# A change to a kernel

A Trainium2 kernel in raw Bass. Each change is traced through the code before it is run; then its result is given, and at the end why.

## The inputs

From the reference program:

~~~python
D_MODEL = 1024
BATCH = 1
SEQ = 256
DEPTH = 2
CTX_LEN = 256
GRID_W = 64
D_MIX = D_MODEL
DIFF_HEADS = 4
DIFF_HEAD_DIM = 32
DIFF_V_DIM = 2 * DIFF_HEAD_DIM
DIFF_WIDTH = DIFF_HEADS * DIFF_V_DIM
HGRN_HEADS = 4
HGRN_K = 128
HGRN_V = 128
HGRN_WIDTH = HGRN_HEADS * HGRN_V
HGRN_CHUNK = 32
SWA_Q_HEADS = 4
SWA_KV_HEADS = 2
SWA_GROUP = SWA_Q_HEADS // SWA_KV_HEADS
SWA_HEAD_DIM = 64
SWA_WIDTH = SWA_Q_HEADS * SWA_HEAD_DIM
WINDOW = 128
Q_BLOCK = 128
D_FF = 2816
N_EXPERTS = 8
TOP_K = 2
ROPE_BASE = 10000.0
NORM_EPS = 1e-6
IN_SIZES = (DIFF_WIDTH,) * 3 + (HGRN_WIDTH,) * 5 + (SWA_WIDTH, SWA_KV_HEADS * SWA_HEAD_DIM, SWA_KV_HEADS * SWA_HEAD_DIM)
D_IN = sum(IN_SIZES)
N_DENSE = (DEPTH + 1) // 2
N_MOE = DEPTH // 2
F32 = jnp.float32
kernel_name = 'hymba_style_diffusion_hybrid_trunk'
_drawn_inputs = setup_inputs
def setup_inputs(seed: int = 0) -> dict:
    key = jax.random.key(seed)
    ks = jax.random.split(key, 24)
    nrm = lambda k, shape, s: jax.random.normal(k, shape, F32) * s
    gain = lambda k, shape: 1.0 + 0.02 * jax.random.normal(k, shape, F32)
    return {
        'x': nrm(ks[0], (BATCH, SEQ, D_MODEL), 1.0),
        'c': nrm(ks[1], (BATCH, D_MODEL), 1.0),
        'ctx': nrm(ks[2], (BATCH, CTX_LEN, D_MODEL), 1.0),
        'c_ctx': nrm(ks[3], (D_MODEL,), 1.0),
        'ada_w': nrm(ks[4], (DEPTH, D_MODEL, 6 * D_MODEL), 0.5 * D_MODEL ** -0.5),
        'ada_b': nrm(ks[5], (DEPTH, 6 * D_MODEL), 0.02),
        'norm_mix_g': gain(ks[6], (DEPTH, D_MODEL)),
        'norm_ffn_g': gain(ks[7], (DEPTH, D_MODEL)),
        'w_in': nrm(ks[8], (DEPTH, D_MODEL, D_IN), D_MODEL ** -0.5),
        'w_out': nrm(ks[9], (DEPTH, D_MIX, D_MODEL), D_MIX ** -0.5),
        'diff_qk_norm_g': gain(ks[10], (DEPTH, 2, DIFF_HEAD_DIM)),
        'diff_lambda': nrm(ks[11], (DEPTH, 4, DIFF_HEAD_DIM), 0.1),
        'diff_subln_g': gain(ks[12], (DEPTH, DIFF_V_DIM)),
        'hgrn_lb_logits': nrm(ks[13], (2, DEPTH, HGRN_WIDTH), 0.5),
        'hgrn_norm_g': gain(ks[14], (DEPTH, HGRN_V)),
        'swa_qk_norm_g': gain(ks[15], (DEPTH, 2, SWA_HEAD_DIM)),
        'swa_sink': nrm(ks[16], (DEPTH, SWA_Q_HEADS), 0.5),
        'ffn_w1': nrm(ks[17], (N_DENSE, D_MODEL, D_FF), D_MODEL ** -0.5),
        'ffn_w3': nrm(ks[18], (N_DENSE, D_MODEL, D_FF), D_MODEL ** -0.5),
        'ffn_w2': nrm(ks[19], (N_DENSE, D_FF, D_MODEL), D_FF ** -0.5),
        'moe_router': nrm(ks[20], (N_MOE, D_MODEL, N_EXPERTS), D_MODEL ** -0.5),
        'moe_w1': nrm(ks[21], (N_MOE, N_EXPERTS, D_MODEL, D_FF), D_MODEL ** -0.5),
        'moe_w3': nrm(ks[22], (N_MOE, N_EXPERTS, D_MODEL, D_FF), D_MODEL ** -0.5),
        'moe_w2': nrm(ks[23], (N_MOE, N_EXPERTS, D_FF, D_MODEL), D_FF ** -0.5),
    }
def setup_inputs(seed=0):
    import zlib
    import numpy as np
    out = dict(_drawn_inputs(seed))
    spreads = {}
    factors = {'norm_mix_g': 6.389,
     'norm_ffn_g': 3.872,
     'diff_qk_norm_g': 8.0,
     'diff_lambda': 2.712,
     'diff_subln_g': 50.52,
     'hgrn_lb_logits': 8.0,
     'hgrn_norm_g': 6.904,
     'swa_qk_norm_g': 8.0,
     'swa_sink': 8.0}
    for name, (base, spread) in spreads.items():
        noise = np.random.default_rng([zlib.crc32(name.encode()), seed]).standard_normal(out[name].shape)
        drawn = base * np.exp(spread * noise) if base else spread * noise
        out[name] = jnp.asarray(drawn.astype(out[name].dtype))
    for name, factor in factors.items():
        out[name] = (out[name] * factor).astype(out[name].dtype)
    return out
~~~

## The kernel

This version passes the check below. Parts that the changes do not touch are left out, as marked.

~~~python
from contextlib import ExitStack
import math
import numpy as np
import concourse.bass as bass
import concourse.mybir as mybir
F32 = mybir.dt.float32
U8 = mybir.dt.uint8
BF16 = mybir.dt.bfloat16
I32 = mybir.dt.int32
ALU = mybir.AluOpType
ACT = mybir.ActivationFunctionType
AX = mybir.AxisListType
P = 128
D = 1024
KC = D // P
NT = 4
CTX_TILES, LAT_TILES = (0, 1), (2, 3)
DEPTH = 2
D_IN = 3840
D_FF = 2816
FC = D_FF // P
# ... lines 22 to 24 left out
WINDOW = 128
NH = 4
# ... lines 27 to 35 stand in the diff
    k = np.zeros((P, K_ALL), np.float32)
    def put(name, a):
        a = np.asarray(a, np.float32)
        k[:a.shape[0], K_AT[name]:K_AT[name] + a.shape[1]] = a
# ... lines 40 to 46 left out
    for dim, kc, ks in ((32, K_C32, K_S32), (64, K_C64, K_S64)):
# ... lines 48 to 50 left out
        for half, pos in enumerate((row, col)):
# ... lines 52 to 57 left out
        put(ks, s.reshape(2, P, dim).transpose(1, 0, 2).reshape(P, 2 * dim))
    swa = np.zeros((P, 2, P), np.float32)
    for b in range(2):
# ... lines 61 to 71 stand in the diff
    for n, m in enumerate(LEVELS):
        same = s // (2 * m) == t // (2 * m)
# ... lines 74 to 76 left out
def bc(ap, axis, n):
    ap = ap.unsqueeze(axis)
    shape = list(ap.shape)
    shape[axis] = n
    return ap.to_broadcast(shape)
def trunk(nc, t):
    ctx = ExitStack()
    with ctx:
        def sb(name, shape, dt=F32):
            return ctx.enter_context(nc.sbuf_tensor(name, shape, dt))
        sems = {}
        def S(name):
            if name not in sems:
                sems[name] = ctx.enter_context(nc.semaphore(name))
            return sems[name]
        X = sb("X", [P, NT, D])
        GATE = sb("GATE", [P, 2, 2, D])
        K = sb("K", [P, K_ALL])
# ... lines 95 to 101 stand in the diff
        QKG = sb("QKG", [P, DEPTH, 2, 32])
        SUBG = sb("SUBG", [P, DEPTH, 64])
        HNG = sb("HNG", [P, DEPTH, 128])
        SQKG = sb("SQKG", [P, DEPTH, 2, 64])
        SINK = sb("SINK", [P, DEPTH, NH])
        NSINK = sb("NSINK", [P, DEPTH, NH])
        LBL = sb("LBL", [P, 2, DEPTH, NH])
        LBT = sb("LBT", [P, 6, 2, NH])
# ... lines 110 to 116 stand in the diff
        def kc(name, w=None):
            return K[:, K_AT[name]:K_AT[name] + (w or K_WIDTH[name])]
        ident = kc(K_ID)
        def A(at, *shape):
            n = int(np.prod(shape))
            a = int(at * 256)
            v = ARENA[:, a:a + n]
            names = "abcde"[:len(shape)]
            if len(shape) == 1:
                return v
            return v.rearrange(f"p ({' '.join(names)}) -> p {' '.join(names)}", **dict(zip(names[1:], shape[1:])))
        ST = [A(0, NH, 512), A(8, NH, 512)]
# ... lines 129 to 135 left out
        V = A(72, NT, 512)
        G = A(80, NT, 512)
        AQK = A(88, NT, 512)
        AV = A(96, NT, 256)
        CQKV = A(100, NT, 512)
# ... lines 141 to 147 left out
        EX = A(24, 4, 2, 512)
        AT = A(40, 2, 512)
# ... lines 150 to 160 stand in the diff
            return v[:, 0], v[:, 1]
        ACTH, ACTL = parts(16, 44, FC, 512)
        HTH, HTL = parts(113, 16, KC, 512)
        MTH, MTL = parts(0, 16, KC, 512)
        WSPLIT = [parts(61 + 16 * i, 16, KC, 512) for i in range(2)]
        HSPLIT = [parts(145 + 8 * i, 8, KC // 2, 512) for i in range(2)]
# ... lines 167 to 173 stand in the diff
            "s_kt": 6, "s_kd": 6, "s_kv": 6, "s_st": 6 * NH, "s_o": NT, "t_tp": 7,
            "a_msk": 2 * 2 * NH, "o_gated": 2 * NT,
# ... lines 176 to 179 left out
        for step in ("s", "mx", "nb", "exp", "r", "ratio", "p", "pt", "at", "pv", "o"):
# ... lines 181 to 190 stand in the diff
        def rows_of(v):
            return v.rearrange("p k n -> p (k n)").rearrange("p (c n) -> p c n", n=D)
        def item(key, place, pieces, used, split=False, part=lambda v: v):
# ... lines 194 to 200 stand in the diff
                free[b] = used
            if split:
                kind = "H" if place[0] == "H" else "W"
                users = slot_users[kind]
                hi, lo = (HSPLIT if kind == "H" else WSPLIT)[len(users) % 2]
                it["number"] = len(slot_users["H"]) + len(slot_users["W"]) + 1
                it["hi"], it["lo"] = part(hi), part(lo)
                it["slot_free"] = users[-2] if len(users) >= 2 else None
                for b in BLOCKS[place]:
                    free[b] = ("split_lo", it["number"])
                if kind == "H":
                    free[2 + len(users) % 2] = used
                users.append(used)
        def cols(w, a, n):
            return w.rearrange("(k p) n -> p k n", p=P)[:, :, a:a + n]
        def proj_units(L):
            out = []
            lat = LAT_TILES if L == DEPTH - 1 else range(NT)
            for key, kind, c0, w, eng in (
# ... lines 220 to 222 left out
                    ("bg", "N", C_BG, 512, "act"), ("av", "N", C_AV, 256, "dve")):
# ... lines 224 to 231 stand in the diff
        FFN_ITEMS += [("w2", n) for n in range(6)]
        SPLIT_ITEMS = [key for key in FFN_ITEMS if key[0] != "ada"]
        FFN_LOADS = [SPLIT_ITEMS[0], ("ada", 1, 0), SPLIT_ITEMS[1]]
        for j in range(1, 12):
            FFN_LOADS += [SPLIT_ITEMS[j + 1], ("ada", 1, j)]
# ... lines 237 to 244 stand in the diff
                last = max(i for i, u in enumerate(units) if u[0] == key)
                if key == "c":
                    pieces = [(slice(64 * n, 64 * n + 64), cols(t["w_in"][L], C_C + 64 * h, 64))
                              for n, h in enumerate((0, 2, 1, 3))]
                    pieces.append((slice(256, 512), cols(t["w_in"][L], C_C + 256, 256)))
# ... lines 250 to 255 stand in the diff
                    item(("out", L, h, half), f"H{half}",
                         [(slice(0, 512), cols(t["w_out"][L], 512 * h, 512)[:, 4 * half:4 * half + 4, :])],
                         ("out_half", 2 * L + h + 1) if half == 0 else ("out_mm", since(L, "out_mm") + n_out * (h + 1)),
                         split=True)
            if L == 0:
                for key in FFN_LOADS:
                    n = key[-1]
                    place = {"w1": "R0", "w3": "R0", "ada": "R1", "w2": f"R{n % 2}"}[key[0]]
                    if key[0] == "ada":
                        ada_item(1, n, place)
                    elif key[0] == "w2":
                        rows = min(4 * P, D_FF - 4 * P * n)
                        src = t["ffn_w2"][0][4 * P * n:4 * P * n + rows, :].rearrange("(c p) n -> p c n", p=P)
                        item(key, place, [(None, src)], ("ffn_y_mm", n + 1), split=True,
                             part=lambda v, r=rows // P: v[:, 0:2 * r, :])
# ... lines 271 to 275 left out
        def raw_full(eng, key):
            it = items[key]
            eng.wait_ge(S(f"ring_full_{it['place']}"), it["full"])
            return it["raw"]
        def act_split(act, key):
# ... lines 281 to 283 left out
            act.activation(it["hi"], raw, ACT.Copy).then_inc(S("split_hi"), 1)
# ... lines 285 to 292 left out
        def gate(L, which, r):
            return GATE[:, which, r, :] if L == 0 else GATE[:, 0, 1 - which, :]
        ENG = ("pe", "act", "dve", "pool")
        stage_count = {e: 0 for e in ENG}
        def stage_end(eng, me):
            eng.drain().then_inc(S(f"{me}_stage_done"), 1)
            stage_count[me] += 1
            for other in ENG:
                if other != me:
                    eng.wait_ge(S(f"{other}_stage_done"), stage_count[me])
        def rng(L):
            return (0, 1) if L < DEPTH - 1 else (1,)
# ... lines 305 to 381 stand in the diff
                act.wait_ge(S(n + "tp"), KC * v + k + 1)
                for r in sorted({x // 2 for x in tt}):
                    act.activation(HT[:, k, 256 * r:256 * r + 256], B(k % 4)[:, 256 * r:256 * r + 256], ACT.Identity,
                                   bias=MT[:, L, 3 * which, k, r:r + 1],
                                   scale=MT[:, L, 3 * which + 1, k, r:r + 1]).then_inc(S(n + "ht_act"), 1)
        def pool_norm(pool, L, which):
# ... lines 388 to 393 stand in the diff
        def dve_norm(dve, L, which):
            n, tt, v = "norm_", norm_tiles(L, which), 2 * L + which
# ... lines 396 to 401 stand in the diff
                dve.wait_ge(S(n + "tp"), KC * v + k + 1)
                for r in sorted({x // 2 for x in tt}):
                    dve.tensor_scalar(HT[:, k, 256 * r:256 * r + 256], B(k % 4)[:, 256 * r:256 * r + 256],
                                      MT[:, L, 3 * which + 1, k, r:r + 1], MT[:, L, 3 * which, k, r:r + 1],
                                      ALU.mult, ALU.add).then_inc(S(n + "ht_dve"), 1)
        def pe_norm(pe, L, which):
            n, tt, v = "norm_", norm_tiles(L, which), 2 * L + which
# ... lines 409 to 414 stand in the diff
                    mm = pe.transpose(B(k % 4)[:, P * x:P * x + P], XN[:, x, P * k:P * k + P], ident)
                mm.then_inc(S(n + "tp"), 1)
        def proj_places(L):
            seen = {"act": 0, "dve": 0}
# ... lines 419 to 433 stand in the diff
                    else:
                        mm = pe.matmul(B(bank)[:, 0:w], HT[:, k, P * u:P * u + P], slot[:, k, 0:w],
                                       start=k == 0, stop=k == KC - 1)
# ... lines 437 to 442 stand in the diff
                if key == "bq":
                    act.activation(Q[:, u, :], B(bank), ACT.Silu).then_inc(S("proj_act"), 1)
                elif key == "bg":
                    act.activation(G[:, u, :], B(bank), ACT.Silu).then_inc(S("proj_act"), 1)
                else:
                    d = 0 if key == "bff" else 1
                    act.activation(FG[d][:, u, :], B(bank), ACT.Sigmoid)
                    act.activation(KE[d][:, u, :], B(bank), ACT.Sigmoid, scale=-1.0).then_inc(S("proj_act"), 1)
        def dve_proj(dve, L, keys):
            dst = {"aqk": AQK, "c": CQKV, "bi": V, "av": AV}
# ... lines 453 to 458 stand in the diff
            n = "qk_"
# ... lines 460 to 465 left out
            dve.tensor_reduce(STAT[:, 0, 0:64], TMP.rearrange("p a (g d) -> p (a g) d", d=32), AX.X, ALU.add).then_inc(S(n + "ss"), 1)
            dve.tensor_reduce(STAT[:, 0, 64:88].rearrange("p (a g) -> p a g", g=6),
                              TMP2[:, :, 0:384].rearrange("p a (g d) -> p a g d", d=64), AX.X, ALU.add).then_inc(S(n + "ss"), 1)
            dve.wait_ge(S(n + "rstd"), since(L, n + "rstd") + 2)
            dve.tensor_tensor(a3, a3, bc(STAT[:, 2, 0:64], 2, 32), ALU.mult).then_inc(S(n + "x"), 1)
            for x in range(NT):
                v = CQKV[:, x, 0:384].rearrange("p (g d) -> p g d", d=64)
                dve.tensor_tensor(v, v, bc(STAT[:, 2, 64 + 6 * x:70 + 6 * x], 2, 64), ALU.mult).then_inc(S(n + "x"), 1)
# ... lines 474 to 482 left out
        def pool_qk(pool, L):
            n = "qk_"
            pool.wait_ge(S(n + "ss"), since(L, n + "ss") + 2)
            pool.tensor_scalar(STAT[:, 1, 0:64], STAT[:, 0, 0:64], 1.0 / 32, EPS, ALU.mult, ALU.add).then_inc(S(n + "ms"), 1)
            pool.tensor_scalar(STAT[:, 1, 64:88], STAT[:, 0, 64:88], 1.0 / 64, EPS, ALU.mult, ALU.add).then_inc(S(n + "ms"), 1)
            pool.wait_ge(S(n + "ms"), since(L, n + "ms") + 2)
            pool.tensor_tensor(STAT[:, 2, 0:64], STAT[:, 1, 0:64], NEGH[:, :], ALU.pow).then_inc(S(n + "rstd"), 1)
            pool.tensor_tensor(STAT[:, 2, 64:88], STAT[:, 1, 64:88], NEGH[:, 0:24], ALU.pow).then_inc(S(n + "rstd"), 1)
            pool.wait_ge(S(n + "gained"), since(L, n + "gained") + 4)
            for x in LAT_TILES:
                for src, dim, g, kcos, ksin in ((AQK[:, x, :], 32, 16, K_C32, K_S32),
# ... lines 494 to 499 left out
                    turned = TMP2[:, x, 0:w].rearrange("p (g h b f) -> p g h b f", h=2, b=2, f=nf)
                    halves = src.rearrange("p (g h b f) -> p g h b f", h=2, b=2, f=nf)
                    sh = s.rearrange("p (h b f) -> p h b f", h=2, b=2)
                    for b in range(2):
                        pool.tensor_tensor(turned[:, :, :, b, :], halves[:, :, :, 1 - b, :],
                                           bc(sh[:, :, b, :], 1, g), ALU.mult).then_inc(S(n + "turned"), 1)
                    pool.tensor_tensor(TMP[:, x, 0:w].rearrange("p (g d) -> p g d", d=dim), v, bc(c, 1, g),
                                       ALU.mult).then_inc(S(n + "turned"), 1)
# ... lines 508 to 557 left out
        def dve_take(dve, L, d, n_level):
# ... lines 559 to 562 left out
            if n_level < 0:
                for h in range(NH):
                    src = B(4 * d + h)[:, a:].rearrange("p (x t) -> p x t", t=P)
                    dst = ST[d][:, h, a:].rearrange("p (x t) -> p x t", t=P)
                    ins = dve.tensor_tensor(dst, src, bc(ident, 1, nt), ALU.mult)
            else:
                for h in range(NH):
                    src = B(4 * d + h)[:, a:].rearrange("p (x t) -> p x t", t=P)
                    dst = ST[d][:, h, a:].rearrange("p (x t) -> p x t", t=P)
                    dve.wait_ge(S(n + "taken"), since(L, n + "taken") + n_level + 1)
                    ins = dve.copy_predicated(dst, bc(M8[:, d, n_level, :], 1, nt), src)
# ... lines 574 to 786 left out
        def dve_att(dve, L):
            n, us = "a_", units(L)
            for s in range(len(us) + 4):
                if s < len(us):
                    kind, h, x = us[s]
# ... lines 792 to 799 left out
                    else:
                        src = B(2 * (s % 2))[:, 0:nk]
                        if x in LAT_TILES:
# ... lines 803 to 806 left out
                            dst = MSK[:, w % 2, :]
# ... lines 808 to 816 left out
                            src = dst
# ... lines 818 to 821 left out
                if 1 <= s <= len(us):
                    u = s - 1
                    kind, h, x = us[u]
# ... lines 825 to 841 left out
                if s >= 4:
                    u = s - 4
                    kind, h, x = us[u]
# ... lines 845 to 872 left out
        def act_out(act, L):
# ... lines 874 to 876 left out
            for k in range(KC):
                act.wait_ge(S(n + "tp"), KC * L + k + 1)
                act.activation(MTH[:, k, a:], B(k % 4)[:, a:], ACT.Copy).then_inc(S(n + "mt_hi"), 1)
            for half in range(2):
                act_split(act, ("out", L, 1, half))
        def dve_out(dve, L):
# ... lines 883 to 892 left out
            for h in range(2):
                for j, x in enumerate(ts):
# ... lines 895 to 898 left out
                    c = slice(512 * h, 512 * h + 512)
                    dve.tensor_tensor(YT[:, i % 2, :], B(i), gate(L, 0, x // 2)[:, c], ALU.mult).then_inc(S(n + "gated"), 1)
# ... lines 901 to 915 stand in the diff
                            pe.wait_ge(S("ffn_lo"), FC - 2 if c == 0 else c + 1)
                        for x in range(NT):
                            for n, (a, w) in enumerate(((ACTH, hi), (ACTH, lo), (ACTL, hi))):
                                for h in range(2):
                                    at = D * (c - 4 * key[1]) + 512 * h
# ... lines 921 to 923 left out
                else:
# ... lines 925 to 927 left out
                    for c in range(FT[key[1]][1] // P):
# ... lines 929 to 931 left out
                        for w in (hi, lo):
                            if c == 0 and w is lo:
                                pe.wait_ge(S("split_lo"), number)
                            for k in range(KC):
                                if i == 0 and key[0] == "w1" and w is hi:
                                    pe.wait_ge(S("in_lo"), k + 1)
                                for x in (HTH, HTL) if w is hi else (HTH,):
                                    mm = pe.matmul(B(b0 + i % 3), w[:, k, P * c:P * c + P], x[:, k, :],
# ... lines 940 to 948 stand in the diff
                act.activation(HTH[:, k, :], HT[:, k, :], ACT.Copy).then_inc(S("in_hi"), 1)
            for key in FFN_ITEMS:
# ... lines 951 to 957 stand in the diff
                            act.wait_ge(S("ffn_u_mm"), i + 1)
                            if i >= 4:
                                act.wait_ge(S("ffn_lo"), i - 3)
                            act.activation(UT[:, i % 4, :], B(i % 3), ACT.Silu).then_inc(S("ffn_u"), 1)
                        else:
                            act.wait_ge(S("ffn_act"), i + 1)
                            act.activation(ACTH[:, i, :], UT[:, i % 4, :], ACT.Copy).then_inc(S("ffn_hi"), 1)
        def dve_ffn(dve):
# ... lines 966 to 968 left out
            pending = None
            for key in FFN_ITEMS:
# ... lines 971 to 983 stand in the diff
                        for i in chunks:
# ... lines 985 to 1006 left out
        UA = A(132, D_FF)
# ... lines 1008 to 1043 left out
        def dve_route(dve):
            step = [0]
            def then(ins):
                step[0] += 1
                ins.then_inc(S("r_step"), 1)
                dve.wait_ge(S("r_step"), step[0])
# ... lines 1050 to 1310 left out
        def dve_moe_last(dve):
            for j in range(4):
                v = Y[:, j // 2, 512 * (j % 2):512 * (j % 2) + 512]
                dve.tensor_tensor(v, B(4 + j), v, ALU.add).then_inc(S("y_added"), 1)
            dve.wait_ge(S("y_added"), 4)
        def dve_last(dve):
# ... lines 1317 to 1327 stand in the diff
                 (SUBG[:, :, :], t["diff_subln_g"].partition_broadcast(P)),
# ... lines 1329 to 1331 left out
        for L in range(DEPTH):
# ... lines 1333 to 1337 left out
        def dve_setup(dve):
            step = [0]
            def then(ins):
# ... lines 1341 to 1347 stand in the diff
            l0, l1 = LBL[:, :, 0, :], LBL[:, :, 1, :]
            then(dve.tensor_tensor(LBT[:, 0, :, :], l0, l1, ALU.max))
            then(dve.tensor_tensor(LBT[:, 1, :, :], l0, LBT[:, 0, :, :], ALU.subtract))
            dve.tensor_tensor(LBT[:, 2, :, :], l1, LBT[:, 0, :, :], ALU.subtract).then_inc(S("lb_ready"), 1)
            for L in range(DEPTH):
                for j in range(2):
                    then(dve.tensor_tensor(LAMV[:, L, 2 * j, :], LAMV[:, L, 2 * j, :], LAMV[:, L, 2 * j + 1, :], ALU.mult))
                    then(dve.tensor_reduce(LAM[:, L, j:j + 1], LAMV[:, L, 2 * j, :], AX.X, ALU.add))
            dve.sem_inc(S("lam_ready"), 1)
            dve.wait_ge(S("setup_exp"), 1)
            then(dve.tensor_tensor(LBT[:, 3, :, :], LBT[:, 1, :, :], LBT[:, 2, :, :], ALU.add))
            then(dve.reciprocal(LBT[:, 3, :, :], LBT[:, 3, :, :]))
            then(dve.tensor_tensor(LBT[:, 1, :, :], LBT[:, 1, :, :], LBT[:, 3, :, :], ALU.mult))
            then(dve.tensor_tensor(LBT[:, 2, :, :], LBT[:, 2, :, :], LBT[:, 3, :, :], ALU.mult))
            then(dve.tensor_tensor(LBT[:, 2, :, :], LBT[:, 2, :, :], LBT[:, 1, :, :], ALU.add))
            then(dve.tensor_tensor(LBT[:, 4, :, :], LBT[:, 2, :, :], LBT[:, 1, :, :], ALU.subtract))
            then(dve.tensor_scalar(LBT[:, 5, :, :], LBT[:, 4, :, :], -1.0, 1.0, ALU.mult, ALU.add))
            for L in range(DEPTH):
# ... lines 1366 to 1390 stand in the diff
                for dst, src in it["loads"]:
                    sp.dma_start(dst, src).then_inc(S(f"ring_full_{it['place']}"), 16)
            sp_moe(sp)
            sp.wait_ge(S("x_done"), 1)
            sp.dma_start(t["out"][0].rearrange("(a p) n -> p a n", p=P), X[:, 2:4, :]).then_inc(S("stored"), 16)
# ... lines 1396 to 1404 stand in the diff
                    if stage:
# ... lines 1406 to 1418 left out
            stage_end(pe, "pe")
            pe_moe_last(pe)
# ... lines 1421 to 1430 stand in the diff
                    if stage:
# ... lines 1432 to 1441 left out
            act_moe(act)
            stage_end(act, "act")
# ... lines 1444 to 1451 stand in the diff
                    if stage:
# ... lines 1453 to 1455 left out
                stage_end(pool, "pool")
            for _ in range(3):
# ... lines 1458 to 1467 stand in the diff
                dve_mix_in(dve, L)
                stage_end(dve, "dve")
# ... lines 1470 to 1499 left out
def kernel(**inputs):
# ... lines 1501 to 1504 left out
    k, masks = constants()
# ... lines 1506 to 1513 left out
~~~

## The check

Each version is built for the chip and then run in the instruction-level simulator with its race detector on. The run must end, and the outputs must be finite and agree with the reference within bounds. A version can fail by a data race, a semaphore race, a deadlock, NaN or inf, wrong values, a read of memory that it has not written, or a refusal by the build. The simulator fills memory that was never written with NaN and refuses most reads of bytes that still belong to an earlier tile.

## Change 1, to the kernel above

~~~diff
--- before.py
+++ after.py
@@ -27,9 +27,9 @@
 C_AQK, C_AV, C_BQ, C_BI, C_BFF, C_BFB, C_BG, C_C = 0, 512, 768, 1280, 1792, 2304, 2816, 3328
 LEVELS = [1, 2, 4, 8, 16, 32, 64]
 FT = [(0, 512), (512, 512), (1024, 512), (1536, 512), (2048, 512), (2560, 256)]
-K_ID, K_TRI, K_ONE, K_IOTA, K_C32, K_S32, K_C64, K_S64, K_SWA, K_REV, K_SELT, K_E12 = range(12)
+K_ID, K_TRI, K_ONE, K_IOTA, K_C32, K_S32, K_C64, K_S64, K_SWA, K_REV, K_SELT, K_E12, K_SEL8 = range(13)
 K_WIDTH = {K_ID: 128, K_TRI: 128, K_ONE: 128, K_IOTA: 128, K_C32: 64, K_S32: 64, K_C64: 128,
-           K_S64: 128, K_SWA: 256, K_REV: 16, K_SELT: 256, K_E12: 24}
+           K_S64: 128, K_SWA: 256, K_REV: 16, K_SELT: 256, K_E12: 24, K_SEL8: 8}
 K_AT = {k: sum(K_WIDTH[j] for j in range(k)) for k in K_WIDTH}
 K_ALL = sum(K_WIDTH.values())
 def constants():
@@ -61,11 +61,14 @@
         swa[:, b] = np.where(np.abs((b * P + i)[:, None] - ((1 - b) * P + i)[None, :]) <= WINDOW, 0.0, -1e30)
     put(K_SWA, swa.reshape(P, -1))
     put(K_REV, np.broadcast_to(np.tile(8.0 - np.arange(8), 2), (P, 16)))
-    sel = np.zeros((2, 2, P))
-    sel[0, 0] = sel[1, 1] = 1
-    put(K_SELT, sel.reshape(2, -1))
-    e12 = np.zeros((12, 12, 2))
-    e12[np.arange(12), np.arange(12)] = 1
+    sel, sel8, e12 = np.zeros((P, 2, P)), np.zeros((P, 8)), np.zeros((12, 12, 2))
+    for r in range(2):
+        for g in range(4):
+            sel[32 * g + r, r] = 1
+            sel8[32 * g + r, 2 * g + r] = 1
+        e12[np.arange(12), np.arange(12), r] = 1
+    put(K_SELT, sel.reshape(P, -1))
+    put(K_SEL8, sel8)
     put(K_E12, e12.reshape(12, -1))
     m8 = np.zeros((P, 2, len(LEVELS), P), np.float32)
     s, t = i[:, None], i[None, :]
@@ -95,7 +98,7 @@
         M8 = sb("M8", [P, 2, len(LEVELS), P], U8)
         ARENA = sb("ARENA", [P, 161 * 256])
         MT = sb("MT", [P, DEPTH, 6, KC, 2])
-        SC = sb("SC", [P, KC, 2])
+        SC = sb("SC", [P, KC, 32])
         CIN = sb("CIN", [P, KC, 2])
         GMIX = sb("GMIX", [P, DEPTH, KC])
         GFFN = sb("GFFN", [P, DEPTH, KC])
@@ -110,7 +113,7 @@
         LAM = sb("LAM", [P, DEPTH, 6])
         ROUT = sb("ROUT", [P, KC, N_EXP])
         NEGH = sb("NEGH", [P, 64])
-        STAT = sb("STAT", [P, 4, 96])
+        STAT = sb("STAT", [P, 3, 96])
         PS = ctx.enter_context(nc.psum_tensor("PS", [P, 8, 512], F32))
         def B(i):
             return PS[:, i, :]
@@ -150,11 +153,11 @@
         MSK = A(44, 2, 512)
         OT = A(48, NT, 512)
         AST = A(56, 6, 32, 2)
-        LAMV = A(0, DEPTH, 4, 32)
+        LAMV = A(68, DEPTH, 4, 32)
         MASKF = A(60, 2 * len(LEVELS) * P)
         YT = A(24, 2, 512)
-        ADAB = A(101, 512)
-        MROW = A(103, 2, 512)
+        ADAB = [A(124, 512), A(101, 512)]
+        MROW = [A(126, 512), A(103, 512)]
         def parts(at, kib, *shape):
             v = ARENA[:, 256 * at:256 * (at + kib)].bitcast(BF16).rearrange(
                 "p (h a b) -> p h a b", h=2, b=shape[-1])
@@ -167,7 +170,6 @@
         UT = A(93, 4, 512)
         FTMP = A(61, 8, 512)
         in_layer0 = {
-            "adab_loaded": 16, "ada_mm": 12, "ada_row": 12, "ada_spread": 12, "ada_cp": 12,
             "proj_mm": 8 * NT, "proj_act": 4 * NT, "proj_dve": 4 * NT,
             "qk_sq": 2, "qk_ss": 2, "qk_ms": 2, "qk_rstd": 2, "qk_x": 1 + NT, "qk_gained": 4, "qk_turned": 12,
             "qk_rotated": 4,
@@ -181,10 +183,11 @@
             in_layer0["a_" + step] = 2 * NH * NT
         def since(L, name):
             return L * in_layer0[name]
-        RAW_AT = {"R0": A(129, KC, 512), "R1": A(145, KC, 512), "E0": A(0, KC, 512), "E1": A(16, KC, 512),
+        RAW_AT = {"R0": A(129, KC, 512), "R1": A(145, KC, 512), "E0": A(40, KC, 512), "E1": A(72, KC, 512),
+                  "E2": A(24, KC, 512),
                   "H0": A(129, KC // 2, 512), "H1": A(137, KC // 2, 512)}
-        BLOCKS = {"R0": (0, 1), "R1": (2, 3), "E0": (4,), "E1": (5,), "H0": (0,), "H1": (1,)}
-        free = {}
+        BLOCKS = {"R0": (0, 1), "R1": (2, 3), "E0": (4,), "E1": (5,), "E2": (6,), "H0": (0,), "H1": (1,)}
+        free = {6: ("norm_tp", KC)}
         loads = {place: 0 for place in RAW_AT}
         slot_users = {"W": [], "H": []}
         items = {}
@@ -194,7 +197,8 @@
             loads[place] += 16 * len(pieces)
             it = dict(place=place, full=loads[place], raw=part(RAW_AT[place]),
                       place_free=sorted({free[b] for b in BLOCKS[place] if b in free}),
-                      loads=[(RAW_AT[place][:, :, where] if where else rows_of(part(RAW_AT[place])), src)
+                      loads=[(ada_view(RAW_AT[place]) if where == "ada" else
+                              RAW_AT[place][:, :, where] if where else rows_of(part(RAW_AT[place])), src)
                              for where, src in pieces])
             items[key] = it
             for b in BLOCKS[place]:
@@ -224,8 +228,12 @@
                 for u in (lat if key == "bg" else range(4)):
                     out.append((key, u, kind, c0, w, eng))
             return out
+        def ada_view(v):
+            return v.rearrange("p k n -> p (k n)").rearrange("p (k n) -> p k n", n=2048)
         def ada_item(L, j, place):
-            item(("ada", L, j), place, [(slice(0, 512), cols(t["ada_w"][L], 512 * j, 512))], ("ada_mm", 12 * L + j + 1))
+            i, kk = divmod(j, 4)
+            src = t["ada_w"][L].rearrange("(k p) n -> p k n", p=P)[:, 2 * kk:2 * kk + 2, 2048 * i:2048 * i + 2048]
+            item(("ada", L, j), place, [("ada", src)], ("ada_mm", 12 * L + j + 1))
         FFN_ITEMS = []
         for n in range(len(FT)):
             FFN_ITEMS += [("w1", n), ("ada", 1, 2 * n), ("w3", n), ("ada", 1, 2 * n + 1)]
@@ -237,8 +245,8 @@
         FFN_LOADS += SPLIT_ITEMS[13:]
         for L in range(DEPTH):
             if L == 0:
-                for j in range(12):
-                    ada_item(0, j, ("R0", "R1", "E0", "E1")[j % 4])
+                for j in range(4):
+                    ada_item(0, j, ("R0", "R1", "E0", "E1")[j])
             units = proj_units(L)
             for g, key in enumerate(dict.fromkeys(u[0] for u in units)):
                 c0, w = next((u[3], u[4]) for u in units if u[0] == key)
@@ -250,6 +258,9 @@
                 else:
                     pieces = [(slice(0, w), cols(t["w_in"][L], c0, w))]
                 item((key, L), f"R{g % 2}", pieces, ("proj_mm", since(L, "proj_mm") + last + 1))
+                if L == 0 and 1 <= g < 5:
+                    for j in (2 * g + 2, 2 * g + 3):
+                        ada_item(0, j, ("E2", "E1")[j % 2])
             n_out = NT if L == 0 else 2
             for h in range(2):
                 for half in range(2):
@@ -305,77 +316,92 @@
         def tiles(L):
             return range(NT) if L < DEPTH - 1 else LAT_TILES
         block = ctx.enter_context(nc.Block())
-        def ada_banks(L, j):
-            return (j % 2, 2) if L == 0 else (6, 7)
+        ADA_ACC = 7
+        def ada_steps(L, i):
+            turned = [("turned", 0, 0)]
+            if i == 0:
+                return turned
+            return turned + [("gate", 2 * (i - 1) + half, r) for half in range(2) for r in rng(L)]
+        def ada_bank(L, i):
+            return 7 if (L, i) in ((0, 1), (0, 2)) else 6
+        ada_first, count = {}, 0
+        for L in range(DEPTH):
+            for i in range(3):
+                ada_first[L, i] = count
+                count += len(ada_steps(L, i))
+        def ada_end(L, i):
+            return ada_first[L, i] + len(ada_steps(L, i))
         def pe_ada_mm(pe, L, j):
-            w = raw_full(pe, ("ada", L, j))
-            if j == 0:
-                pe.wait_ge(S("adab_loaded"), 16 * (L + 1))
-            if j >= 2 - L:
-                pe.wait_ge(S("ada_row"), 12 * L + j - 1 + L)
-            ps = B(ada_banks(L, j)[0])[0:2, :]
-            e12 = K[0:12, K_AT[K_E12] + 2 * j:K_AT[K_E12] + 2 * j + 2]
-            pe.matmul(ps, e12, ADAB[0:12, :], start=True, stop=False)
-            for k in range(KC):
-                mm = pe.matmul(ps, SC[:, k, :], w[:, k, :], start=False, stop=k == KC - 1)
+            i, kk = divmod(j, 4)
+            w = ada_view(raw_full(pe, ("ada", L, j)))
+            ps = B(ADA_ACC)
+            if kk == 0:
+                if 3 * L + i >= 1:
+                    pe.wait_ge(S("ada_row"), 3 * L + i)
+                if (L, i) in ((0, 2), (1, 0)):
+                    pe.wait_ge(S("ada_cp"), ada_first[L, i])
+            for n in range(2):
+                for g in range(4):
+                    mm = pe.matmul(ps[32 * g:32 * g + 32, :], SC[:, 2 * kk + n, :], w[:, n, 512 * g:512 * g + 512],
+                                   start=kk == 0 and n == 0, stop=False)
+            if kk == 3:
+                if i == 0:
+                    pe.wait_ge(S("adab_loaded"), 16 * (L + 1))
+                for g in range(4):
+                    at = K_AT[K_E12] + 2 * (4 * i + g)
+                    mm = pe.matmul(ps[32 * g:32 * g + 2, :], K[0:12, at:at + 2], ADAB[L][0:12, :], start=False, stop=True)
             mm.then_inc(S("ada_mm"), 1)
-        def pe_ada_spread(pe, L, j):
-            pe.wait_ge(S("ada_row"), 12 * L + j + 1)
-            if j >= 1:
-                pe.wait_ge(S("ada_cp"), 12 * L + j)
-            b = ada_banks(L, j)[1]
-            if j // 2 in (2, 5):
-                for r in rng(L):
-                    sel = K[0:2, K_AT[K_SELT] + P * r:K_AT[K_SELT] + P * r + P]
-                    mm = pe.matmul(B(b + r * (1 - L)), sel, MROW[0:2, j % 2, :], start=True, stop=True)
+        def act_ada_row(act, L, i):
+            act.wait_ge(S("ada_mm"), 12 * L + 4 * i + 4)
+            if 3 * L + i >= 1:
+                act.wait_ge(S("ada_spread"), ada_first[L, i])
+            act.activation(MROW[L], B(ADA_ACC), ACT.Copy).then_inc(S("ada_row"), 1)
+        def pe_ada_spread(pe, L, i, step):
+            kind, g, r = ada_steps(L, i)[step]
+            n, b = ada_first[L, i] + step, ada_bank(L, i)
+            if step == 0:
+                pe.wait_ge(S("ada_row"), 3 * L + i + 1)
+            if n >= 1:
+                pe.wait_ge(S("ada_cp"), n)
+            if kind == "turned":
+                for c in range(4):
+                    mm = pe.matmul(B(b)[:, 8 * c:8 * c + 8], MROW[L][:, P * c:P * c + P], kc(K_SEL8), start=True, stop=True)
             else:
-                for c in range(4):
-                    mm = pe.matmul(B(b)[:, 2 * c:2 * c + 2], MROW[0:2, j % 2, P * c:P * c + P],
-                                   ident[0:2, 0:2], start=True, stop=True)
+                rows = slice(32 * g, 32 * g + 2)
+                sel = K[rows, K_AT[K_SELT] + P * r:K_AT[K_SELT] + P * r + P]
+                mm = pe.matmul(B(b), sel, MROW[L][rows, :], start=True, stop=True)
             mm.then_inc(S("ada_spread"), 1)
-        def act_ada_row(act, L, j):
-            act.wait_ge(S("ada_mm"), 12 * L + j + 1)
-            if j >= 2:
-                act.wait_ge(S("ada_spread"), 12 * L + j - 1)
-            act.activation(MROW[0:2, j % 2, :], B(ada_banks(L, j)[0])[0:2, :], ACT.Copy).then_inc(S("ada_row"), 1)
-        def dve_ada_cp(dve, L, j):
-            m, half = j // 2, j % 2
-            c = slice(512 * half, 512 * half + 512)
-            b = ada_banks(L, j)[1]
-            dve.wait_ge(S("ada_spread"), 12 * L + j + 1)
-            if m in (2, 5) and L == 0:
-                dve.tensor_copy(GATE[:, m // 3, :, c], PS[:, b:b + 2, :]).then_inc(S("ada_cp"), 1)
-            elif m in (2, 5):
-                dve.tensor_copy(gate(L, m // 3, 1)[:, c], B(b)).then_inc(S("ada_cp"), 1)
-            else:
-                dve.tensor_copy(MT[:, L, m, 4 * half:4 * half + 4, :],
-                                B(b)[:, 0:8].rearrange("p (c r) -> p c r", r=2)).then_inc(S("ada_cp"), 1)
-        def dve_ada_gain(dve, L):
-            dve.wait_ge(S("ada_cp"), 12 * L + 12)
-            for m, g in ((1, GMIX), (4, GFFN)):
-                dve.scalar_tensor_tensor(out=MT[:, L, m, :, :], in0=MT[:, L, m, :, :], scalar=1.0,
-                                         in1=bc(g[:, L, :], 2, 2), op0=ALU.add, op1=ALU.mult)
-        def pe_ada(pe):
-            for j in range(13):
-                if j < 12:
-                    pe_ada_mm(pe, 0, j)
-                if j >= 1:
-                    pe_ada_spread(pe, 0, j - 1)
-        def act_ada(act):
-            for j in range(12):
-                act_ada_row(act, 0, j)
-        def dve_ada(dve):
-            for j in range(12):
-                dve_ada_cp(dve, 0, j)
-            dve_ada_gain(dve, 0)
+        def dve_ada_cp(dve, L, i, step):
+            kind, g, r = ada_steps(L, i)[step]
+            b = ada_bank(L, i)
+            dve.wait_ge(S("ada_spread"), ada_first[L, i] + step + 1)
+            if kind == "gate":
+                half = g % 2
+                dve.tensor_copy(gate(L, i - 1, r)[:, 512 * half:512 * half + 512], B(b)).then_inc(S("ada_cp"), 1)
+                return
+            src = B(b)[:, 0:32].rearrange("p (c m h r) -> p m h c r", c=4, m=2, h=2)
+            for m in {0: (0, 1), 1: (3,), 2: (4,)}[i]:
+                ins = dve.tensor_copy(MT[:, L, m, :, :].rearrange("p (h c) r -> p h c r", h=2), src[:, m % 2])
+            ins.then_inc(S("ada_cp"), 1)
+        def dve_ada_gain(dve, L, m):
+            g = {1: GMIX, 4: GFFN}[m]
+            dve.wait_ge(S("ada_cp"), ada_first[L, 0 if m == 1 else 2] + 1)
+            dve.scalar_tensor_tensor(out=MT[:, L, m, :, :], in0=MT[:, L, m, :, :], scalar=1.0, in1=bc(g[:, L, :], 2, 2),
+                                     op0=ALU.add, op1=ALU.mult).then_inc(S("ada_gained"), 1)
         def norm_tiles(L, which):
             return list(range(NT)) if which == 0 else list(tiles(L))
         def act_norm(act, L, which):
             n, tt, v = "norm_", norm_tiles(L, which), 2 * L + which
             for x in tt:
+                if v == 0 and x % 2 == 0:
+                    act.wait_ge(S("ctx_loaded" if x == 0 else "x_loaded"), 16)
                 act.activation(A(0, D), X[:, x, :], ACT.Square,
                                accum_out=STAT[:, 0, x:x + 1]).then_inc(S(n + "ss"), 1)
                 act.wait_ge(S(n + "ss"), 4 * v + tt.index(x) + 1)
+            if v == 0:
+                act_setup(act)
+                act_ada_row(act, 0, 0)
+                act.wait_ge(S("ada_gained"), 1)
             if v == 1:
                 act_split(act, SPLIT_ITEMS[0])
             for k in range(1, KC, 2):
@@ -388,6 +414,8 @@
             n, tt, v = "norm_", norm_tiles(L, which), 2 * L + which
             a, b = tt[0], tt[-1] + 1
             pool.wait_ge(S(n + "ss"), 4 * v + len(tt))
+            if v == 0:
+                pool.wait_ge(S("filled"), 2)
             pool.tensor_scalar(STAT[:, 1, a:b], STAT[:, 0, a:b], 1.0 / D, EPS, ALU.mult, ALU.add).then_inc(S(n + "ms"), 1)
             pool.wait_ge(S(n + "ms"), v + 1)
             pool.tensor_tensor(STAT[:, 2, a:b], STAT[:, 1, a:b], NEGH[:, 0:b - a], ALU.pow).then_inc(S(n + "rstd"), 1)
@@ -396,6 +424,11 @@
             dve.wait_ge(S(n + "rstd"), v + 1)
             for x in tt:
                 dve.tensor_scalar(XN[:, x, :], X[:, x, :], STAT[:, 2, x:x + 1], None, ALU.mult).then_inc(S(n + "xn"), 1)
+            if v == 0:
+                dve_setup(dve)
+                dve_ada_cp(dve, 0, 0, 0)
+                dve_ada_gain(dve, 0, 1)
+                dve.wait_ge(S("ada_gained"), 1)
             if v == 1:
                 dve_split(dve, SPLIT_ITEMS[0])
             for k in range(0, KC, 2):
@@ -409,6 +442,8 @@
             nr = len({x // 2 for x in tt})
             pe.wait_ge(S(n + "xn"), 4 * v + len(tt))
             for k in range(KC):
+                if v == 0 and k == 4:
+                    pe_ada_spread(pe, 0, 0, 0)
                 if k >= 4:
                     pe.wait_ge(S(n + ("ht_act" if k % 2 else "ht_dve")), 8 * v + nr * ((k - 4) // 2 + 1))
                 for x in tt:
@@ -419,15 +454,25 @@
             for key, u, kind, c0, w, eng in proj_units(L):
                 i = seen[eng]
                 seen[eng] += 1
-                yield key, u, kind, w, eng, (0 if eng == "act" else 4) + i % 4, i
+                yield key, u, kind, w, eng, i % 4 if eng == "act" else 4 + i % 3, i
+        ADA_IN_PROJ = {}
+        for j in range(4, 12):
+            ADA_IN_PROJ.setdefault((2, 3, 4, 5, 9, 10, 11, 12)[j - 4], []).append(("mm", j))
+        for i, at in ((1, 6), (2, 13)):
+            for step in range(5):
+                ADA_IN_PROJ.setdefault(at + step // 2, []).append(("spread", i, step))
         def pe_proj(pe, L):
             last = None
-            for key, u, kind, w, eng, bank, i in proj_places(L):
+            for n, (key, u, kind, w, eng, bank, i) in enumerate(proj_places(L)):
+                if L == 0:
+                    for what, *args in ADA_IN_PROJ.get(n, ()):
+                        (pe_ada_mm if what == "mm" else pe_ada_spread)(pe, 0, *args)
                 if key != last:
                     slot = raw_full(pe, (key, L))
                     last = key
-                if i >= 4:
-                    pe.wait_ge(S(f"proj_{eng}"), since(L, f"proj_{eng}") + i - 3)
+                banks = 4 if eng == "act" else 3
+                if i >= banks:
+                    pe.wait_ge(S(f"proj_{eng}"), since(L, f"proj_{eng}") + i - banks + 1)
                 for k in range(KC):
                     if kind == "T":
                         mm = pe.matmul(B(bank), slot[:, k, P * u:P * u + P], HT[:, k, :], start=k == 0, stop=k == KC - 1)
@@ -437,6 +482,8 @@
                 mm.then_inc(S("proj_mm"), 1)
         def act_proj(act, L):
             for n, (key, u, kind, w, eng, bank, i) in enumerate(proj_places(L)):
+                if L == 0 and n in (6, 13):
+                    act_ada_row(act, 0, 1 if n == 6 else 2)
                 if eng != "act":
                     continue
                 act.wait_ge(S("proj_mm"), since(L, "proj_mm") + n + 1)
@@ -453,6 +500,11 @@
             for n, (key, u, kind, w, eng, bank, i) in enumerate(proj_places(L)):
                 if key not in keys:
                     continue
+                if L == 0 and n in (6, 13):
+                    for step in range(5):
+                        dve_ada_cp(dve, 0, 1 if n == 6 else 2, step)
+                    if n == 13:
+                        dve_ada_gain(dve, 0, 4)
                 dve.wait_ge(S("proj_mm"), since(L, "proj_mm") + n + 1)
                 dve.tensor_copy(dst[key][:, u, :], B(bank)[:, 0:w]).then_inc(S("proj_dve"), 1)
         def dve_qk(dve, L):
@@ -901,15 +953,17 @@
                     dve.wait_ge(S(n + "gated"), since(L, n + "gated") + i + 1)
                     dve.tensor_tensor(X[:, x, c], X[:, x, c], YT[:, i % 2, :], ALU.add).then_inc(S(n + "added"), 1)
         def pe_ffn(pe):
-            pending = None
+            pending = []
             for key in FFN_ITEMS:
                 if key[0] == "ada":
                     pe_ada_mm(pe, 1, key[2])
-                    pending = key[2]
+                    if key[2] % 4 == 3:
+                        pending = [(key[2] // 4, step) for step in range(len(ada_steps(1, key[2] // 4)))]
                 elif key[0] == "w2":
                     if key[1] == 0:
-                        pe_ada_spread(pe, 1, 11)
-                        pe.wait_ge(S("ada_cp"), 24)
+                        for i, step in pending:
+                            pe_ada_spread(pe, 1, i, step)
+                        pe.wait_ge(S("ada_cp"), ada_end(1, 2))
                     hi, lo = (v.rearrange("p k n -> p (k n)") for v in pe_parts(pe, key))
                     for c in range(4 * key[1], min(4 * key[1] + 4, FC)):
                         if c == 0 or c >= 20:
@@ -940,9 +994,9 @@
                                                    start=k == 0 and w is hi and x is HTH,
                                                    stop=k == KC - 1 and w is lo)
                         mm.then_inc(S(sem), 1)
-                        if pending is not None:
-                            pe_ada_spread(pe, 1, pending)
-                            pending = None
+                        if pending:
+                            i_ada, step = pending.pop(0)
+                            pe_ada_spread(pe, 1, i_ada, step)
         def act_ffn(act):
             for k in range(KC):
                 act.wait_ge(S("norm_ht_act" if k % 2 else "norm_ht_dve"), 8 + 2 * (k // 2 + 1))
@@ -951,7 +1005,8 @@
                 if key in SPLIT_ITEMS[:-1]:
                     act_split(act, SPLIT_ITEMS[SPLIT_ITEMS.index(key) + 1])
                 if key[0] == "ada":
-                    act_ada_row(act, 1, key[2])
+                    if key[2] % 4 == 3:
+                        act_ada_row(act, 1, key[2] // 4)
                 elif key[0] != "w2":
                     for i in range(4 * key[1], min(4 * key[1] + 4, FC)):
                         if key[0] == "w1":
@@ -971,13 +1026,14 @@
                 if key in SPLIT_ITEMS[:-1]:
                     dve_split(dve, SPLIT_ITEMS[SPLIT_ITEMS.index(key) + 1])
                 if key[0] == "ada":
-                    pending = key[2]
-                    if pending == 11:
-                        dve_ada_cp(dve, 1, pending)
-                        dve_ada_gain(dve, 1)
-                elif key[0] != "w2":
+                    if key[2] % 4 == 3:
+                        pending = key[2] // 4
+                else:
                     if pending is not None:
-                        dve_ada_cp(dve, 1, pending)
+                        for step in range(len(ada_steps(1, pending))):
+                            dve_ada_cp(dve, 1, pending, step)
+                        if pending != 1:
+                            dve_ada_gain(dve, 1, 1 if pending == 0 else 4)
                         pending = None
                     if key[0] == "w3":
                         chunks = range(4 * key[1], min(4 * key[1] + 4, FC))
@@ -1317,11 +1373,7 @@
             dve.tensor_tensor(Y, Y, gate(1, 1, 1).unsqueeze(1).to_broadcast([P, 2, D]), ALU.mult).then_inc(S("y_gated"), 1)
             dve.wait_ge(S("y_gated"), 1)
             dve.tensor_tensor(X[:, 2:4, :], X[:, 2:4, :], Y, ALU.add).then_inc(S("x_done"), 1)
-        SMALL = [(K[:, :], t["consts"]), (MASKF, t["masks"]),
-                 (X[:, 0:2, :], t["ctx"][0].rearrange("(a p) n -> p a n", p=P)),
-                 (X[:, 2:4, :], t["x"][0].rearrange("(a p) n -> p a n", p=P)),
-                 (CIN[:, :, 0:1], t["c_ctx"].rearrange("(k p a) -> p k a", p=P, a=1)),
-                 (CIN[:, :, 1:2], t["c"].rearrange("a (k p) -> p k a", p=P)),
+        SMALL = [(MASKF, t["masks"]),
                  (ROUT[:, :, :], t["moe_router"][0].rearrange("(k p) e -> p k e", p=P)),
                  (QKG[:, :, :, :], t["diff_qk_norm_g"].partition_broadcast(P)),
                  (LAMV[:, :, :, :], t["diff_lambda"].partition_broadcast(P)),
@@ -1341,7 +1393,6 @@
                 step[0] += 1
                 ins.then_inc(S("setup_step"), 1)
                 dve.wait_ge(S("setup_step"), step[0])
-            then(dve.memset(NEGH[:, :], -0.5))
             dve.wait_ge(S("small_loaded"), 16 * len(SMALL))
             then(dve.tensor_copy(M8.rearrange("p a b c -> p (a b c)"), MASKF))
             then(dve.tensor_scalar(NSINK[:, :, :], SINK[:, :, :], -1.0, None, ALU.mult))
@@ -1366,25 +1417,38 @@
                 lam_init = 0.8 - 0.6 * math.exp(-0.3 * L)
                 then(dve.tensor_tensor(LAM[:, L, 4:5], LAM[:, L, 3:4], LAM[:, L, 2:3], ALU.subtract))
                 then(dve.tensor_scalar(LAM[:, L, 5:6], LAM[:, L, 4:5], -lam_init, None, ALU.add))
+        def dve_fill(dve):
+            dve.memset(SC[:, :, :], 0.0).then_inc(S("filled"), 1)
+            dve.memset(NEGH[:, :], -0.5).then_inc(S("filled"), 1)
+        def act_load(act):
+            for dst, src in SMALL:
+                act.dma_start(dst, src, allow_slow_non_contiguous=True).then_inc(S("small_loaded"), 16)
+        def act_silu_c(act):
+            act.wait_ge(S("filled"), 1)
+            act.wait_ge(S("cin_loaded"), 32)
+            act.activation(SC[:, :, 0:2], CIN[:, :, :], ACT.Silu).then_inc(S("sc_ready"), 1)
         def act_setup(act):
-            act.wait_ge(S("small_loaded"), 16 * len(SMALL))
-            act.activation(SC[:, :, :], CIN[:, :, :], ACT.Silu)
             act.wait_ge(S("lb_ready"), 1)
             act.wait_ge(S("lam_ready"), 1)
             act.activation(LAM[:, :, 2:4], LAM[:, :, 0:2], ACT.Exp)
             act.activation(LBT[:, 1:3, :, :], LBT[:, 1:3, :, :], ACT.Exp).then_inc(S("setup_exp"), 1)
-        ADA_STAGE = (1, 9)
-        MOE_STAGE = 9 * DEPTH
+        FFN_STAGE = 7
+        MOE_STAGE = 16
         @block.sync
         def _(sp):
-            for dst, src in SMALL:
-                sp.dma_start(dst, src, allow_slow_non_contiguous=True).then_inc(S("small_loaded"), 16)
+            for r, src in enumerate((t["c_ctx"].rearrange("(k p a) -> p k a", p=P, a=1),
+                                     t["c"].rearrange("a (k p) -> p k a", p=P))):
+                sp.dma_start(CIN[:, :, r:r + 1], src, allow_slow_non_contiguous=True).then_inc(S("cin_loaded"), 16)
+            sp.dma_start(X[:, 0:2, :], t["ctx"][0].rearrange("(a p) n -> p a n", p=P)).then_inc(S("ctx_loaded"), 16)
+            sp.dma_start(X[:, 2:4, :], t["x"][0].rearrange("(a p) n -> p a n", p=P)).then_inc(S("x_loaded"), 16)
+            sp.dma_start(K[:, :], t["consts"]).then_inc(S("consts_loaded"), 16)
             for key, it in items.items():
                 if key[0] == "ada" and key[2] == 0:
                     L = key[1]
-                    for other in ENG:
-                        sp.wait_ge(S(f"{other}_stage_done"), ADA_STAGE[L])
-                    sp.dma_start(ADAB[0:12, :], t["ada_b"][L].rearrange("(a n) -> a n", n=512)).then_inc(
+                    if L == 1:
+                        for other in ENG:
+                            sp.wait_ge(S(f"{other}_stage_done"), FFN_STAGE)
+                    sp.dma_start(ADAB[L][0:12, :], t["ada_b"][L].rearrange("(a n) -> a n", n=512)).then_inc(
                         S("adab_loaded"), 16)
                 for sem, value in it["place_free"]:
                     sp.wait_ge(S(sem), value)
@@ -1396,9 +1460,10 @@
             sp.wait_ge(S("stored"), 16)
         @block.tensor
         def _(pe):
-            stage_end(pe, "pe")
-            pe_ada(pe)
-            stage_end(pe, "pe")
+            pe.wait_ge(S("consts_loaded"), 16)
+            pe.wait_ge(S("sc_ready"), 1)
+            for j in range(4):
+                pe_ada_mm(pe, 0, j)
             for L in range(DEPTH):
                 for stage in (lambda e, l: pe_norm(e, l, 0), pe_mix_in, pe_states, pe_qkt,
                               pe_att, None, pe_out):
@@ -1421,10 +1486,8 @@
             stage_end(pe, "pe")
         @block.scalar
         def _(act):
-            act_setup(act)
-            stage_end(act, "act")
-            act_ada(act)
-            stage_end(act, "act")
+            act_load(act)
+            act_silu_c(act)
             for L in range(DEPTH):
                 for stage in (lambda e, l: act_norm(e, l, 0), act_proj, act_states, act_qkt,
                               act_att, None, act_out):
@@ -1444,8 +1507,6 @@
             stage_end(act, "act")
         @block.gpsimd
         def _(pool):
-            stage_end(pool, "pool")
-            stage_end(pool, "pool")
             for L in range(DEPTH):
                 for stage in (lambda e, l: pool_norm(e, l, 0), pool_mix_in, None,
                               None, lambda e, l: pool_post(e, l, "hp", 128), lambda e, l: pool_post(e, l, "dp", 64), None):
@@ -1458,10 +1519,7 @@
                 stage_end(pool, "pool")
         @block.vector
         def _(dve):
-            dve_setup(dve)
-            stage_end(dve, "dve")
-            dve_ada(dve)
-            stage_end(dve, "dve")
+            dve_fill(dve)
             for L in range(DEPTH):
                 dve_norm(dve, L, 0)
                 stage_end(dve, "dve")
~~~

### Trace

1. Hunks in the diff's order.
- Constants: K_SELT spreads over 128 rows; K_SEL8 is new, 8 wide.
- Buffers: SC grows to `[P, KC, 32]`; STAT shrinks to 3 rows.
- Arena: LAMV to 68; ADAB and MROW become one per layer, at 124/126 and 101/103.
- Ring places: E0 at 40, E1 at 72, new E2 at 24, with `free = {6: ("norm_tp", KC)}`.
- Ada items: each is now 2 k-rows by 2048 columns. Layer 0 creates j=0..3 first and j=4..11 between the projection items.
- Ada functions: accumulation in bank 7, spread in bank 6 or 7; semaphores ada_mm, ada_row, ada_spread, ada_cp, ada_gained.
- Norm: setup, first spread, copy and gain run inside norm v=0.
- Projection: DVE banks become 4..6; ADA_IN_PROJ puts matmul and spread steps between units.
- FFN: ada steps grouped by four.
- Loads: SMALL goes to the ACT queue; X, CIN and K go on sync with their own semaphores. The first two stages disappear.

2. New matmul operands. `ps[32 * g:32 * g + 32, :]` starts at partitions 0, 32, 64, 96, and SC supplies 32 stationary columns. The Trainium skill (PSUM, TensorE) has output starts at 0/32/64/96 as column tiles and one bank per matmul of 512 fp32; bank 7 is 512 wide. Start is set on n=0 of kk=0 for each g, each in its own quadrant, and has_written bits are cleared per bank and quadrant, so four open groups in bank 7 do not clear one another. The bias matmul writes 2 rows of each group without start and adds. Columns 2..31 of SC come from `dve.memset(SC[:, :, :], 0.0)`, so MROW rows 2..31 of each quadrant are zeros, not unwritten. This closes.

3. Who writes the inputs before the first read? ACT waits `filled` 1 and `cin_loaded` 32, then increments sc_ready. PE waits consts_loaded 16 and sc_ready 1. ADAB[0] is loaded before ada item 0 and waited at kk=3, i=0 by `adab_loaded` 16. X is waited by ACT on ctx_loaded and x_loaded; DVE reads X after rstd, which follows all four squares. NEGH is covered by Pool's `filled` 2. Closed.

4. Does norm v=0 block itself? PE runs ada j=0..3, so ada_mm reaches 4, then transposes k=0..3 with no wait on HT. ACT finishes the squares, Pool gives rstd, DVE gives xn. DVE's setup increments lb_ready and lam_ready; ACT answers with setup_exp, then waits ada_mm 4 and increments ada_row to 1. PE at k=4 spreads step 0 into bank 6 after ada_row 1. DVE copies, gains, and ada_gained 1 releases both engines to write HT. No cycle here.

5. Arena. MASKF is 60..67 KiB and LAMV 68..69, clear of E0 (40..56) and E1 (72..88). E1 covers V and G, and E2 covers 24..40. The lines that place XN, HT, FG, KE, Q and TMP are left out, so overlap with E2 cannot be settled here.

6. The sync queue for layer 0. It walks `items.items()` in insertion order and, per item, executes `sp.wait_ge(S(sem), value)` before its `dma_start`, so a blocked item blocks all later ones. Groups have four units each: `for u in (lat if key == "bg" else range(4))`, with `lat` equal to `range(NT)` at layer 0, agreeing with `"proj_mm": 8 * NT`. The inserted order is:
- ada 0..3;
- g0 in R0, waiting ada_mm 1;
- g1 in R1, waiting ada_mm 2;
- ada 4 in E2 (norm_tp 8); ada 5 in E1 (ada_mm 4);
- g2 in R0, waiting proj_mm 4;
- ada 6 in E2 (ada_mm 5); ada 7 in E1 (ada_mm 6);
- g3 in R1, waiting proj_mm 8;
- ada 8 (ada_mm 7); ada 9 (ada_mm 8);
- g4 in R0, waiting on g2's use, `last + 1` = 12, so proj_mm 12;
- ada 10 (ada_mm 9); ada 11 (ada_mm 10).

7. The PE order. The tuple `(2, 3, 4, 5, 9, 10, 11, 12)[j - 4]` puts mm 4, 5, 6, 7 before units 2, 3, 4, 5, and mm 8, 9, 10, 11 before units 9, 10, 11, 12. Does each load come free before its unit?
- mm 4 and 5 at n=2, 3: they need only norm_tp 8 and ada_mm 4. Fine.
- mm 6 at n=4: it sits behind g2's proj_mm 4. Units 0..3 are done. Fine. mm 7 at n=5 needs ada_mm 6, from mm 5. Fine.
- mm 8 at n=9: behind g3's proj_mm 8, met after unit 7. Fine. mm 9 at n=10 needs ada_mm 8, from mm 7. Fine.
- mm 10 at n=11: behind g4's proj_mm 12.

8. Follow mm 10. At n=11 the loop runs `pe_ada_mm` before unit 11's matmuls. `raw_full` waits ring_full_E2 for the fourth E2 load: j=4, 6, 8, 10 give 16, 32, 48, 64. PE has finished units 0..10, so proj_mm is 11. Sync is parked at g4 with proj_mm 12 and has issued only three E2 loads, so ring_full_E2 is 48. PE waits for 64, sync for unit 11.

9. Can anything else break that cycle? proj_mm is incremented only by `mm.then_inc(S("proj_mm"), 1)` on PE. E2 loads are issued only by the sync loop; the ACT queue carries SMALL only. Could g4's free entry be older than g2's? `free[b] = used` for blocks 0 and 1 was last set by g2's R0 item; the ada items between go to E1 and E2, blocks 5 and 6. So the value is 12 for both blocks. The cycle stands, whatever the key order in the omitted lines.

10. The other projection places up to there. At unit 6, ACT's `act_ada_row(0, 1)` needs ada_mm 8, reached by mm 7 at n=5. Spread steps go in at n=6, 7, 8 through bank 7 in ada_cp order. mm 8 waits ada_row 2 and ada_cp 6; DVE's five copies bring ada_cp to 6, if unit 6 is a DVE key, which the omitted list settles. DVE units use banks 4..6 and bank 6 is shared only with the turned spread of norm v=0, already copied. If that key assumption failed, the outcome would again be a stall.

11. Weighing. The cycle in steps 6 to 8 is certain on every schedule: the sync queue waits proj_mm 12 ahead of ada 10, and PE needs ada 10 before unit 11. The unseen arena overlap in step 5 is only possible. Nothing traced before unit 11 fails. The forecast is a hang in the first layer's projection.

Verdict before the run: it deadlocks (chance of passing: 4 in 100).

### Result

The version deadlocked.

~~~text
DeadlockException: Deadlock detected!
simulate(): machine quiescent with 66 timeline(s) still parked — deadlock:
  core 0 I-5650: parked on SemWait { wait: SyncWait { sync_type: semaphore, id: 112, ant_name: Some("proj_mm"), wait_mode: sem_ge_imm, wait_value: Some(12), wait_reg: None }, receive_overhead_ns: 8 }
  core 0 I-655: parked on SemWait { wait: SyncWait { sync_type: semaphore, id: 111, ant_name: Some("ring_full_E2"), wait_mode: sem_ge_imm, wait_value: Some(64), wait_reg: None }, receive_overhead_ns: 29 }
[cut]
~~~

## Trying a fix

Steps 6 to 8 found this: sync waits `proj_mm` 12 for g4, and I-655 is PE's `ring_full_E2` 64 wait for ada 10, placed before unit 11 completes that count. The repair must put matmul 10 after unit 11. Moving it to unit 12, ahead of matmul 11, preserves load order and `ada_mm` order.

~~~diff
--- before.py
+++ after.py
@@ -458,5 +458,5 @@
         ADA_IN_PROJ = {}
         for j in range(4, 12):
-            ADA_IN_PROJ.setdefault((2, 3, 4, 5, 9, 10, 11, 12)[j - 4], []).append(("mm", j))
+            ADA_IN_PROJ.setdefault((2, 3, 4, 5, 9, 10, 12, 12)[j - 4], []).append(("mm", j))
         for i, at in ((1, 6), (2, 13)):
             for step in range(5):
~~~

Unit 11 now brings `proj_mm` to 12 before PE asks for ada 10, so g4, ada 10 and ada 11 can load. Matmul 11 still precedes the third row and its spreads at unit 13. The earlier matmuls have their loads. No count or space changes. The risk is a fault hidden beyond unit 11: arena overlap with E2 or E1, or the left-out key order. DVE groups at units 4 to 7 and 12 to 15 are likely, which favours a pass. Chance of passing: 83 in 100.

The patched version passed the check.

The run confirms that the schedule now completes; it was not run on a chip. The patch cures the fault. It gives up the spacing of matmuls 10 and 11, which now both stand before unit 12, and keeps the rest of the change. By the code, creating ada 10 and 11 before g4's item would serve too, untested here, so the try's "must" was too strong. The forecast's DVE groups were a guess at left-out lines, marked likely.

## Why change 1 failed

The deciding rule comes from the code: on an in-order issuing queue, a load behind another item's wait is issued only after that wait ends, so the work that ends the wait must not depend on that load.

A chip would hang too: the Trainium skill has DMA semaphore waits on the issuing sequencer, and names unsatisfiable waits as a cause of hangs.

In the starting kernel `pe_ada` consumed all twelve layer-0 ada items before any projection unit.

The trace in hindsight. The forecast of the trace was right, and step 8 decided it; steps 6, 7 and 9 recount correctly. Step 10 rested on the left-out key list, "if unit 6 is a DVE key". To reach the wait for ada 10, PE had to pass mm 8 and its wait for `ada_cp` 6. That count needs the five copies guarded by n = 6, so unit 6 is a DVE key. Step 5 left E2's overlap open because lines are left out. The deadlock does not settle it; the patched version keeps that layout and passes, which clears it for the simulator only.

To carry over. When prefetch loads are interleaved on one in-order issuing queue, check for each load that every wait ahead of it on the queue can be met without any work that comes after its consumer's wait for that load.
